# A change to a kernel

A Trainium2 kernel in raw Bass. Each change is traced through the code before it is run; then its result is given, and at the end why.

## The inputs

From the reference program:

~~~python
D_MODEL = 1024
BATCH = 1
SEQ = 1024
DEPTH = 1
DEC_BATCH = 8
DEC_SEQ = 1
PAST_LEN = 8192
PAGE_SIZE = 128
CONV_DIM = D_MODEL // 2
CONV_WIDTH = 31
RET_HEADS = 4
RET_QK_DIM = 128
RET_V_DIM = 256
RET_QK_WIDTH = RET_HEADS * RET_QK_DIM
RET_V_WIDTH = RET_HEADS * RET_V_DIM
RET_CHUNK = 128
FFN_DIM = 4 * D_MODEL
ROPE_BASE = 10000.0
EPS = 1e-6
IN_SIZES = (CONV_DIM, CONV_DIM, RET_QK_WIDTH, RET_QK_WIDTH, RET_V_WIDTH, RET_V_WIDTH, D_MODEL, D_MODEL)
IN_COLS = sum(IN_SIZES)
IN_SPLITS = [int(s) for s in np.cumsum(IN_SIZES)[:-1]]
kernel_name = "gated_conformer_retention_decoder_step"
_drawn_inputs = setup_inputs
def setup_inputs(seed: int = 0) -> dict:
    key = jax.random.key(seed)
    ks = jax.random.split(key, 20)
    f32 = jnp.float32
    def nrm(k, shape, scale):
        return jax.random.normal(k, shape, f32) * scale
    def gain(k, n):
        return 1.0 + nrm(k, (DEPTH, n), 0.02)
    return {
        "x_prompt": nrm(ks[0], (BATCH, SEQ, D_MODEL), 1.0),
        "x_sample": nrm(ks[1], (DEC_BATCH, DEC_SEQ, D_MODEL), 1.0),
        "cache_conv": nrm(ks[2], (DEPTH, DEC_BATCH, CONV_WIDTH - 1, CONV_DIM), 0.5),
        "state_ret": nrm(ks[3], (DEPTH, DEC_BATCH, RET_HEADS, RET_QK_DIM, RET_V_DIM), 0.5),
        "norm_mix_pre": gain(ks[4], D_MODEL),
        "norm_mix_post": gain(ks[5], D_MODEL),
        "w_in": nrm(ks[6], (DEPTH, D_MODEL, IN_COLS), D_MODEL ** -0.5),
        "w_dw": nrm(ks[7], (DEPTH, CONV_WIDTH, CONV_DIM), CONV_WIDTH ** -0.5),
        "b_dw": nrm(ks[8], (DEPTH, CONV_DIM), 0.01),
        "conv_ln_w": gain(ks[9], CONV_DIM),
        "conv_ln_b": nrm(ks[10], (DEPTH, CONV_DIM), 0.01),
        "w_conv_out": nrm(ks[11], (DEPTH, CONV_DIM, D_MODEL), CONV_DIM ** -0.5),
        "w_ret_out": nrm(ks[12], (DEPTH, RET_V_WIDTH, D_MODEL), RET_V_WIDTH ** -0.5),
        "w_o": nrm(ks[13], (DEPTH, D_MODEL, D_MODEL), D_MODEL ** -0.5),
        "norm_ffn_pre": gain(ks[14], D_MODEL),
        "norm_ffn_post": gain(ks[15], D_MODEL),
        "w_ffn_up": nrm(ks[16], (DEPTH, D_MODEL, FFN_DIM), D_MODEL ** -0.5),
        "w_ffn_down": nrm(ks[17], (DEPTH, FFN_DIM, D_MODEL), FFN_DIM ** -0.5),
    }
def setup_inputs(seed=0):
    import zlib
    import numpy as np
    out = dict(_drawn_inputs(seed))
    spreads = {}
    factors = {'norm_mix_post': 3.626,
     'b_dw': 5.328,
     'conv_ln_w': 12.313,
     'conv_ln_b': 23.229,
     'norm_ffn_pre': 12.868,
     'norm_ffn_post': 17.837}
    for name, (base, spread) in spreads.items():
        noise = np.random.default_rng([zlib.crc32(name.encode()), seed]).standard_normal(out[name].shape)
        drawn = base * np.exp(spread * noise) if base else spread * noise
        out[name] = __import__('jax').numpy.asarray(drawn.astype(out[name].dtype))
    for name, factor in factors.items():
        out[name] = (out[name] * factor).astype(out[name].dtype)
    return out
~~~

## The kernel

This version passes the check below. Parts that the changes do not touch are left out, as marked.

~~~python
from contextlib import ExitStack
import numpy as np
import concourse.bass as bass
from concourse import mybir
F32 = mybir.dt.float32
F32R = mybir.dt.float32r
ALU = mybir.AluOpType
ACT = mybir.ActivationFunctionType
P = 128
D_MODEL = 1024
SEQ = 1024
DEC = 8
T = SEQ + DEC
CHUNKS = 3
CH = T // CHUNKS
KT = D_MODEL // P
CONV_DIM = 512
CT = CONV_DIM // P
TAPS = 31
HIST = TAPS - 1
UW = HIST + T
# ... lines 22 to 33 left out
SLOT = SLOT_TILES * P
HT = T // 2
HC = HT // 2
QK = KT // 2
# ... lines 38 to 40 left out
GROUPS = UNITS // QK
UPV = UNITS - DIRECT
NV = UPV + UNITS
STEPS = 7
RAW = 4
HL = 2
SCRATCH = 1024
V_PRE, V_POST, V_FPRE, V_FPOST, V_LNW, V_LNB, V_BDW, NVEC = 0, 8, 16, 24, 32, 36, 40, 44
G_XSTAT = 0
G_U, S_U = 1, 0
XU = 21
OFF = 4 * XU
G_AOUT, S_AOUT = 7, 12
EARLY = KT - 2
G_BO0, S_BO0 = 15, 20
# ... lines 56 to 62 stand in the diff
X_G, X_GA, X_GB = (1, 2, 3, 4), (5, 6, 7, 8), (9, 14, 15, 18)
X_KQ, X_V = ((10, 11), (16, 17)), ((12, 13), (19, 20))
# ... lines 65 to 70 stand in the diff
DEC_LOAD = {1: 0, 4: 1, 7: 2, 10: 3, 14: 4, 17: 5, 21: 6, 24: 7}
DEC_STATE = {3: 0, 6: 1, 9: 2, 13: 3, 16: 4, 20: 5, 23: 6, 27: 7}
DEC_OUT = {4: 0, 9: 1, 11: 2, 14: 3, 18: 4, 21: 5, 25: 6, 30: 7}
DEC_COPY = {x + 1: n for x, n in DEC_OUT.items()}
# ... lines 75 to 92 left out
ORDER = (0, 1, 3, 2, 5, 4, 6)
NSLOT = 264
def build(nc, xT, wseq, vecs, wdwT, cacheT, s_in, rope, mask_d, ident_d,
# ... lines 96 to 102 left out
    with ExitStack() as ctx:
        at = [SCRATCH + 128]
        def place(name, shape, dt=F32, offset=None):
            n = 4 * int(np.prod(shape[1:]))
            off = at[0] if offset is None else offset
            if offset is None:
                at[0] += -(-n // 32) * 32
            return nc.alloc_sbuf_tensor_at(name, list(shape), dt, offset=off), off
# ... lines 111 to 117 left out
        u_ext, a_C1 = place("u_ext", [P, CT, UW])
        q0s, _ = place("q0s", [P, 2, T], F32, a_C1 + 4 * 2128)
        conv, a_C2 = place("conv", [P, CT, T])
        xn_h, a_D = place("xn_h", [P, KT, T], F32R)
        xn_l, a_E = place("xn_l", [P, KT, T], F32R)
        gbuf, a_G = place("gbuf", [P, 4, T])
        raw, _ = place("raw", [P, RAW, SLOT])
        w_h, _ = place("w_h", [P, HL, SLOT], F32R)
        w_l, _ = place("w_l", [P, HL, SLOT], F32R)
        a_Y = a_A + 16 * T
        sx_h, _ = place("sx_h", [P, 3, QK, HT], F32R, a_B)
        sx_l2, _ = place("sx_l2", [P, QK, HT], F32R, a_B + 12 * QK * HT)
        sx_l, _ = place("sx_l", [P, 2, QK, HT], F32R, a_A)
        sx_5, _ = place("sx_5", [P, QK, HT], F32, a_G + 4 * QK * HT)
        wx_h, _ = place("wx_h", [P, SLOT], F32R, a_C0)
        wx_l, _ = place("wx_l", [P, SLOT], F32R, a_C0 + 4 * SLOT)
        wx_x, _ = place("wx_x", [P, SLOT], F32, a_C0 + 8 * SLOT)
        wx_y, _ = place("wx_y", [P, SLOT], F32, a_C0 + 12 * SLOT)
# ... lines 136 to 141 stand in the diff
        cva_l, _ = place("cva_l", [P, CT, T], F32R, a_A)
        gt0, _ = place("gt0", [P, 4, T], F32, a_D)
        gt1, _ = place("gt1", [P, 4, T], F32, a_B + 16 * T)
        gb, _ = place("gb", [P, KT, T], F32, a_D)
        bop_b, _ = place("bop_b", [P, 4, T], F32, a_B)
        bop_a, _ = place("bop_a", [P, 2, T], F32, a_A + 8 * T)
        ma, _ = place("ma", [P, KT, T], F32, a_E)
        mg_h, _ = place("mg_h", [P, KT, T], F32R, a_A)
        mg_l, _ = place("mg_l", [P, KT, T], F32R, a_B)
# ... lines 151 to 154 left out
        wp, _ = place("wp", [P, RAW, SLOT], F32, a_C2)
# ... lines 156 to 173 left out
        mix, _ = place("mix", [P, KT, T], F32, a_D)
        tx_l, _ = place("tx_l", [P, KT, T], F32R, a_D)
        wo_h, _ = place("wo_h", [P, 8, SLOT], F32R, a_E)
        wo_l, _ = place("wo_l", [P, 8, SLOT], F32R, a_E + 32 * SLOT)
# ... lines 178 to 185 left out
        vec, _ = place("vec", [P, NVEC])
# ... lines 187 to 217 left out
        def pset(g, n=CH):
            return ps[:, 3 * (g % 2):3 * (g % 2) + 3, 0:n]
        def pch(g, c):
            return ps[:, 3 * (g % 2) + c, 0:CH]
        def t3(ap):
            return ap.rearrange("p (c n) -> p c n", c=CHUNKS)
# ... lines 224 to 235 left out
        w_hi = sem("w_hi")
        w_split = sem("w_split")
        mm = sem("mm")
        ps_free = [sem("ps_free0"), sem("ps_free1")]
# ... lines 240 to 267 left out
        xs_sum = sem("xs_sum")
        xs_hi = sem("xs_hi")
        xs_lo = sem("xs_lo")
        xw_hi = sem("xw_hi")
        xw_lo = sem("xw_lo")
        xw_op = sem("xw_op")
        xw_pm = sem("xw_pm")
        xe_a = sem("xe_a")
        xe_d = sem("xe_d")
# ... lines 277 to 307 left out
        mg_hi = sem("mg_hi")
        mg_lo = sem("mg_lo")
        xa_ld = sem("xa_ld")
        wo_sq = sem("wo_sq")
        wo_sum = sem("wo_sum")
# ... lines 313 to 357 left out
        def done(slot):
            return slot + 1 + HL
        TAB_LD, CV_LD, STG_LD = 0, 64, 80
        R_X, R_LN, R_ON, R_M, R_F = 0, CHUNKS, CHUNKS + 2, CHUNKS + 14, 2 * CHUNKS + 14
        E_WOB = done(S_WOB - 1)
        E_FFN = E_WOB + 2 * CHUNKS + 2
        HALVES = (slice(0, HT), slice(HT, T))
        KHALVES = (slice(0, QK), slice(QK, KT))
        X_OF = ((0, 0, 0), (0, 1, 0), (1, 0, 1), (1, 1, 1), (1, 1, 0), (1, 0, 0), (0, 1, 1))
# ... lines 367 to 372 left out
        EV_UP_A = {"e1": 1, "e3": 2, "e4": 3, "e7": 4}
        EV_UP_D = {"e2": 1, "e5": 2, "e6a": 3, "e6b": 4}
        EV_DOWN = {"e1": 1, "e2": 2, "e3": 3, "e4": 4, "e5": 5, "e6a": 6, "e6b": 7, "e7": 8}
        def evicted(e, v, name):
            if v < UPV and name in EV_UP_A:
                e.wait_ge(ev_a, 4 * v + EV_UP_A[name])
            elif v < UPV:
# ... lines 380 to 382 left out
        def pair(n):
            return ps[:, 2 * n:2 * n + 2, 0:HC]
        def two(ap):
            return ap.rearrange("p (s n) -> p s n", s=2)
        def raw_loads(v):
            return 16 * ((S_FAST + OFF) // RAW + v)
# ... lines 389 to 397 stand in the diff
        EV_X_A = {"e1": 1, "e4": 2, "e3": 3, "e7": 4}
        EV_X_D = {"e2": 1, "e6": 2, "e5": 3}
        def x_done(v, k):
            return 2 * (STEPS * v + k) + 2
        def x_evicted(e, v, name):
            if name in EV_X_A:
                e.wait_ge(xe_a, 4 * v + EV_X_A[name])
            else:
                e.wait_ge(xe_d, 3 * v + EV_X_D[name])
# ... lines 407 to 420 left out
                tiles = vv[p][:, m:m + 2, :]
            return tiles[:, r // 2, :].rearrange("p (a n) -> p a n", a=2)[:, r % 2:r % 2 + n, :]
        def rope_rows(p, o):
            if p == 0:
# ... lines 425 to 430 stand in the diff
            if i in (2, 3, 4):
                if part == 0:
                    return sx_h[:, i - 2, kk, cols]
                return sx_l2[:, kk, cols] if i == 2 else sx_l[:, i - 3, kk, cols]
# ... lines 435 to 440 stand in the diff
        def turn(v, j):
            return 7 * (v - X_RET) + j
        def hq_rows(u, a, b):
            k = slice(a % 4, a % 4 + b - a)
# ... lines 445 to 450 left out
            return (stg_a if b <= 4 else stg_b)[:, k, HT:T]
# ... lines 452 to 469 left out
        def quad_lo(e, i, src, ks=slice(0, QK)):
            x, kh, th = X_OF[i]
            hi, lo = (t[:, KHALVES[kh], HALVES[th]][:, ks, :] for t in ((fx_h, fx_l), (tx_h, tx_l))[x])
            return e.tensor_tensor(lo, src[:, ks, :], hi.bitcast(F32), ALU.subtract)
        def taken(e, g, shift=0):
            e.wait_ge(ps_free[g % 2], shift + (g // 2 + 1))
# ... lines 476 to 487 left out
        def _(sp):
# ... lines 489 to 496 left out
            for n in range(RAW, 2 * RAW):
                sp.dma_start(raw[:, n % RAW, :], wseq[n]).then_inc(raw_ld[n % RAW], 16)
            sp.dma_start(x_in[:, :, 2 * CH:T], xT[:, :, 2 * CH:T]).then_inc(x2_ld, 16)
            sp.dma_start(hist[:], cacheT).then_inc(wdw_ld, 16)
            for n in range(2 * RAW, U_SLOTS):
                sp.wait_ge(w_split, n - RAW + 1)
                sp.dma_start(raw[:, n % RAW, :], wseq[n]).then_inc(raw_ld[n % RAW], 16)
            def unit_weights(v):
                n = U_SLOTS + RAW * v
                if v == 0:
                    for s in range(RAW):
                        sp.wait_ge(w_split, U_SLOTS - RAW + s + 1)
                        sp.dma_start(raw[:, s, :], wseq[n + s]).then_inc(raw_ld[s], 16)
                    return
                sp.wait_ge(xw_op, 4 * (v - 1) + 3)
                sp.wait_ge(xw_lo, STEPS * (v - 1) + 1)
                sp.dma_start(raw[:, 0, :], wseq[n]).then_inc(raw_ld[0], 16)
                sp.wait_ge(xw_op, 4 * (v - 1) + 4)
                sp.wait_ge(xw_lo, STEPS * (v - 1) + 3)
# ... lines 516 to 519 left out
                sp.wait_ge(xw_lo, STEPS * (v - 1) + 6)
                sp.dma_start(raw[:, 3, :], wseq[n + 3]).then_inc(raw_ld[3], 16)
            def rope_tables_in(p, o):
                for c in range(4):
                    if p == 0 and o == 0 and c == 0:
                        sp.wait_ge(cv_out, 32)
                    elif p == 1 and o == 0 and c == 0:
                        sp.wait_ge(cvh_st, 16 * CT)
                        sp.wait_ge(cv_lo, CT)
                    elif p == 1 and o == 0 and c == 3:
                        sp.wait_ge(rp_st, 16)
                    elif o == 1:
                        sp.wait_ge(rope_p, 8 * p + c + 1)
                    sp.dma_start(rtab[c][:], rope[p, 1 - o, c]).then_inc(piece_ld[c], 16)
            def gate_store(v):
# ... lines 535 to 537 left out
                else:
                    sp.wait_ge(xg_sg, 1 + 3 * len(X_G) + 2 * (n - len(X_G)) + (1 if v == X_GB[3] else 2))
                    x_evicted(sp, v, "e7")
                sp.dma_start(gscr[2 * n:2 * n + 2].rearrange("m p (t n) -> p m t n", t=2),
# ... lines 542 to 547 stand in the diff
            for v in range(XU):
                unit_weights(v + 1)
                if v == X_KQ[0][0] - 1:
                    rope_tables_in(0, 0)
# ... lines 552 to 557 left out
            last = XU - 1
            sp.wait_ge(cvh_st, 16 * CT)
            sp.wait_ge(cvl_st, 16 * CT)
            sp.wait_ge(xw_pm, x_done(last, 2))
# ... lines 562 to 565 left out
            sp.wait_ge(xw_pm, x_done(last, 3))
            for j in range(2):
                sp.dma_start(cva_h[:, j, :].bitcast(F32), cscr[0, j]).then_inc(piece_ld[j], 16)
            sp.wait_ge(xw_pm, x_done(last, 5))
# ... lines 570 to 579 left out
            sp.wait_ge(xw_pm, x_done(last, 6))
# ... lines 581 to 613 left out
            def load_quads(g, i):
                x, kh, th = X_OF[i]
# ... lines 616 to 700 left out
        def _(pool):
            pool.memset(zero[:], 0.0).then_inc(z_init, 1)
            pool.wait_ge(z_init, 1)
            def split(s, n, loads, used, hi=None, lo=None):
                hi = w_h[:, s % HL, :] if hi is None else hi
                lo = w_l[:, s % HL, :] if lo is None else lo
                pool.wait_ge(raw_ld[s], loads)
                if used is not None:
                    pool.wait_ge(mm, used)
                pool.tensor_tensor(hi, raw[:, s, :], zero[:, 0:1].broadcast_to([P, SLOT]), ALU.add
                                   ).then_inc(w_hi, 1)
                pool.wait_ge(w_hi, n + 1)
                pool.tensor_tensor(lo, raw[:, s, :], hi.bitcast(F32), ALU.subtract).then_inc(w_split, 1)
# ... lines 714 to 727 left out
            def x_sums(half):
                ks = slice(2 * half, 2 * half + 2)
# ... lines 730 to 732 left out
            def x_sum(k):
# ... lines 734 to 737 left out
                else:
                    pool.wait_ge(xs_sum, half + 1)
                    pool.tensor_tensor(f12, f22, f12, ALU.subtract).then_inc(xs_sum, 1)
            def unit_sum(v, n):
                if n == 0:
                    pool.wait_ge(raw_ld[0], x_loads(v))
                    pool.wait_ge(raw_ld[2], x_loads(v))
                    if v:
                        pool.wait_ge(xw_lo, STEPS * v)
                    pool.tensor_tensor(wx_y[:], raw[:, 0, :], raw[:, 2, :], ALU.subtract).then_inc(xw_op, 1)
                elif n == 1:
                    pool.wait_ge(raw_ld[3], x_loads(v))
                    pool.tensor_tensor(wx_x[:], raw[:, 2, :], raw[:, 3, :], ALU.add).then_inc(xw_op, 1)
                elif n == 2:
                    pool.wait_ge(xw_op, 4 * v + 2)
                    pool.tensor_tensor(raw[:, 2, :], wx_x[:], raw[:, 0, :], ALU.subtract).then_inc(xw_op, 1)
                else:
                    pool.wait_ge(xw_op, 4 * v + 3)
                    pool.wait_ge(xw_lo, STEPS * v + 4)
                    pool.tensor_tensor(wx_y[:], raw[:, 1, :], raw[:, 2, :], ALU.subtract).then_inc(xw_op, 1)
# ... lines 758 to 770 left out
            def unit_low(v, k):
                q = STEPS * v + k
                src = (raw[:, 0, :], raw[:, 1, :], wx_y[:], raw[:, 2, :], raw[:, 3, :], wx_x[:], wx_y[:])[ORDER[k]]
                hi, lo = XRINGS[q % RING]
                pool.wait_ge(xw_hi, q + 1)
                pool.tensor_tensor(lo, src, hi.bitcast(F32), ALU.subtract).then_inc(xw_lo, 1)
            for v in range(XU):
# ... lines 778 to 780 left out
                if v:
                    unit_sum(v, 1)
                unit_low(v, 1)
                if v:
                    unit_sum(v, 2)
                unit_low(v, 2)
                unit_low(v, 3)
                if v == 0:
                    unit_low(0, 4)
                unit_sum(v, 3)
                if v:
                    unit_low(v, 4)
                unit_low(v, 5)
                unit_low(v, 6)
            def product_add(e):
# ... lines 796 to 812 stand in the diff
                cs = slice(c * CH, (c + 1) * CH)
                pool.wait_ge(m_sc, 2 * c + 2)
                pool.tensor_tensor(h_res[:, 4:8, cs], mix[:, 4:8, cs], h_res[:, 4:8, cs], ALU.add
                                   ).then_inc(h_pool, 1)
# ... lines 817 to 819 left out
            split(2, S_FFN + 2, std_loads(S_FFN + 2), None, w2_h[:], w2_l[:])
            split(3, S_FFN + 3, std_loads(S_FFN + 3), None, w3_h[:], w3_l[:])
# ... lines 822 to 824 left out
            for j, (hi, lo) in enumerate(((w_h[:, 0, :], w_l[:, 0, :]), (w_h[:, 1, :], w_l[:, 1, :]),
                                          (w2_h[:], w2_l[:]), (w3_h[:], w3_l[:]))):
                n = S_FFN + 4 + j
                pool.wait_ge(w_hi, n + 1)
                pool.tensor_tensor(lo, raw[:, j, :], hi.bitcast(F32), ALU.subtract).then_inc(w_split, 1)
            def low(v, i):
                q = STEPS * v + i
                src = (raw[:, 0, :], raw[:, 1, :], sum_y[:], raw[:, 2, :], raw[:, 3, :], sum_x[:], sum_y[:])[i]
                hi, lo = RINGS[q % RING]
                pool.wait_ge(q_hi, q + 1)
                pool.tensor_tensor(lo, src, hi.bitcast(F32), ALU.subtract).then_inc(q_lo, 1)
# ... lines 836 to 838 left out
            for t in range(2):
# ... lines 840 to 842 left out
                for m in range(YD, KT):
# ... lines 844 to 847 left out
                    pool.tensor_tensor(f, f, stg_b[:, m - QK, HALVES[1 - t]], ALU.add).then_inc(y_pool, 1)
        @block.tensor
        def _(pe):
# ... lines 851 to 853 left out
            pe.sem_inc(mm, HL)
            pe.sem_inc(ret_b, 1)
# ... lines 856 to 862 left out
            def group8(g, slot, xs, gshift=0, sshift=0, between=None, before=None):
                free_set(pe, g, gshift)
                for half in range(2):
                    pe.wait_ge(w_split, sshift + (slot + half + 1))
                    for sub in range(SLOT_TILES):
                        k = SLOT_TILES * half + sub
                        if before:
                            before(k)
                        out = tile_mms((slot + half) % HL, sub, xs, k, g, k == 0, k == KT - 1)
                        if sub == SLOT_TILES - 1:
                            out.then_inc(mm, 1)
                        if between:
                            between(k)
# ... lines 876 to 944 left out
            def ln_stat(t):
                for s in range(2):
                    at_ = t * HT + s * HC
# ... lines 948 to 985 left out
            def decode_out(p, b, bank, col):
                pe.wait_ge(s_new, b + NRC * p + 2)
                for h in range(2):
                    for e in range(2):
                        at_ = col + 2 * h + e
# ... lines 991 to 994 left out
            def out_stat(p, i):
# ... lines 996 to 998 left out
                elif i == 1:
# ... lines 1000 to 1004 left out
            def decode_bank(x):
                v, j = X_RET + x // 7, x % 7
                return XBANKS[v if j > 1 else v - 1][1]
# ... lines 1008 to 1020 stand in the diff
                        pe.wait_ge(dec_cp, max(read) + 1)
                elif k == 4:
                    x_evicted(pe, v, "e4")
                elif k == 5:
                    x_evicted(pe, v, "e3")
                elif k == 6:
                    x_evicted(pe, v, "e6")
            def unit_product(v, k):
                q = STEPS * v + k
                i = ORDER[k]
                a, b, c = XBANKS[v]
                n = (a, b, c, a, c, a, a)[i]
# ... lines 1033 to 1044 stand in the diff
            def unit_turn(v, j):
                x = turn(v, j)
                y = turn(v, j) + 7 * (X_RET - X_KQ[0][0])
                if y == 5:
# ... lines 1049 to 1074 left out
                if x in DEC_OUT:
# ... lines 1076 to 1079 left out
                    decode_out(0, n, 2 * decode_bank(x), HC + 2 + 4 * n).then_inc(dec_o, 1)
# ... lines 1081 to 1085 left out
            for c in range(NRC):
# ... lines 1087 to 1090 left out
                pe.wait_ge(w_split, slot + 1)
# ... lines 1092 to 1128 left out
                last.then_inc(mm, 1)
            def b_part(g, slot, half, first, last, between=None):
                pe.wait_ge(w_split, slot + 1)
# ... lines 1132 to 1138 left out
                out.then_inc(mm, 1)
# ... lines 1140 to 1157 left out
                b_part(G_BO1 + e, S_BO1 + e, 1, True, True)
            MG = (mg_h, mg_l)
            def merged(k):
                pe.wait_ge(mg_hi, k + 1)
# ... lines 1162 to 1169 stand in the diff
                    pe.wait_ge(on_n, 12)
                if c == 2:
                    pe.wait_ge(m_sc, 2)
                pe.matmul(ps[:, 6 + c % 2, 0:CH], ones[:], gbuf[:, 3, c * CH:(c + 1) * CH],
                          start=True, stop=True).then_inc(m_st, 1)
            for c in range(CHUNKS):
# ... lines 1176 to 1181 stand in the diff
                            if c == 0 and k % SLOT_TILES == 0:
                                pe.wait_ge(w_split, S_WOB + slot + 1)
                            for n, (a, b) in enumerate(PARTS):
                                sub = k % SLOT_TILES
                                out = pe.matmul(pch(g, m), (wo_h, wo_l)[a][:, slot, sub * P:(sub + 1) * P],
                                                MG[b][:, k, c * CH:(c + 1) * CH],
                                                start=(k == 0 and n == 0), stop=(k == KT - 1 and n == 2))
                    out.then_inc(mm, 1)
# ... lines 1190 to 1198 left out
            for c, j in ((0, 0), (1, 0), (0, 1), (1, 1), (2, 0), (2, 1)):
# ... lines 1200 to 1202 left out
                for k in range(KT):
                    if c == 0 and k % SLOT_TILES == 0:
                        pe.wait_ge(w_split, S_FFN + 2 * j + k // SLOT_TILES + 1)
# ... lines 1206 to 1209 left out
                if c == 2:
                    out.then_inc(mm, 1)
                if (c, j) == (0, 0):
                    mix_stat(2)
            for j in range(2):
                g = G_FFN + 2 + j
                free_set(pe, g)
                for half in range(2):
                    pe.wait_ge(w_split, S_FFN + 4 + 2 * j + half + 1)
# ... lines 1219 to 1221 left out
                    out.then_inc(mm, 1)
# ... lines 1223 to 1242 left out
            def product(v, i, between=None):
# ... lines 1244 to 1246 left out
                x, kh, th = X_OF[i]
# ... lines 1248 to 1255 left out
                for s in range(2):
                    if s == 0 or i == 6:
                        bank_ready(v, i, s)
                    for kk in range(QK):
                        for m, (wa, xb) in enumerate(PARTS):
                            at_ = th * HT + s * HC
# ... lines 1262 to 1268 left out
            def h_stat(t):
# ... lines 1270 to 1273 left out
                for s in range(2):
                    at_ = t * HT + s * HC
# ... lines 1276 to 1302 left out
        def _(act):
# ... lines 1304 to 1329 left out
            def weight_hi(n):
                act.wait_ge(raw_ld[n % RAW], 16 * (n // RAW))
                if n >= 2 * RAW:
                    act.wait_ge(mm, done(n - RAW) if n < 2 * RAW + HL else done(n - HL))
                hi = wc_h if n in (6, 7) else w_h
                act.activation(hi[:, n % HL, :], raw[:, n % RAW, :], ACT.Copy).then_inc(w_hi, 1)
            def u_gate(j):
                g = G_U + 2 * j
                if j:
                    act.wait_ge(mm, done(S_U + 4 * j + 1))
# ... lines 1340 to 1342 left out
                act.activation(t3(sgt[:]), pset(g), ACT.Sigmoid).then_inc(ps_free[g % 2], 1)
# ... lines 1344 to 1346 left out
            def x_operand_hi(i):
                if i == 5:
                    act.wait_ge(mm, done(U_SLOTS - 1))
                    act.activation(xn_h[:, 0:QK, HALVES[1]], sx_5[:], ACT.Copy).then_inc(xs_hi, 1)
                    return
                act.wait_ge(xs_sum, 2 * i)
                if i == 2:
                    act.wait_ge(x_st, CHUNKS)
                src = x_in[:, KHALVES[i > 2], HALVES[i < 4]]
                act.activation(sx_h[:, i - 2], src, ACT.Copy).then_inc(xs_hi, 1)
# ... lines 1357 to 1383 left out
            weight_hi(9)
            x_operand_hi(2)
            weight_hi(10)
            u_gate(2)
# ... lines 1388 to 1398 stand in the diff
                if i in (0, 1, 4):
                    act.wait_ge(raw_ld[min(i, 3)], x_loads(v))
                else:
                    act.wait_ge(xw_op, 4 * v + {2: 1, 5: 2, 3: 3, 6: 4}[i])
                src = (raw[:, 0, :], raw[:, 1, :], wx_y[:], raw[:, 2, :], raw[:, 3, :], wx_x[:], wx_y[:])[i]
                act.activation(XRINGS[q % RING][0], src, ACT.Copy).then_inc(xw_hi, 1)
# ... lines 1405 to 1408 left out
            def v_decode_out(p):
                act.wait_ge(vs_T, p + 1)
                act.activation(v_bc[0:DEC], ps[0:DEC, 7, :], ACT.Copy).then_inc(vs_cp, 1)
                act.wait_ge(vs_cp, p + 1)
                act.dma_start(vscr[p], v_bc[0:DEC]).then_inc(vs_st, 16)
            def ln_square(j):
# ... lines 1415 to 1418 left out
                act.activation(u_ext[:, min(j, 1), 0:T], conv[:, j, :], ACT.Square).then_inc(ln_sq, 1)
            def ln_high(n):
                act.wait_ge(ln_sum, 3 * n + 3)
                act.activation(ln_h[:], u_ext[:, 0, 0:T], ACT.Copy).then_inc(stat_hi, 1)
# ... lines 1423 to 1425 left out
            def silu_gate(j):
# ... lines 1427 to 1432 left out
                act.activation(silu[:], conv[:, j, :], ACT.Sigmoid, bias=vec[:, V_LNB + j:V_LNB + j + 1],
                               scale=vec[:, V_LNW + j:V_LNW + j + 1]).then_inc(ln_sg, 1)
            def silu_hi(j):
                act.wait_ge(ln_y, j + 1)
                act.activation(cvq_h[:], conv[:, j, :], ACT.Copy).then_inc(cv_hi, 1)
# ... lines 1438 to 1442 left out
            def chunk_values(p, c):
                act.wait_ge(ret_a, c + NRC * p + 1)
                act.activation(vt_b[:], B7.rearrange("p (a n) -> p a n", a=4), ACT.Copy).then_inc(vt_rdy, 1)
            def chunk_output(p, c):
                act.wait_ge(ret_b, c + NRC * p + 2)
                act.activation(vv[p][:, :, c * RC:(c + 1) * RC], B6.rearrange("p (a n) -> p a n", a=4),
                               ACT.Copy).then_inc(o_out, 1)
# ... lines 1450 to 1531 left out
            def rope_place(p, o, half):
# ... lines 1533 to 1535 left out
                act.activation(qk[p][64:128, m + 1, cs], qk[p][64:128, m, cs], ACT.Copy).then_inc(rope_x, 1)
                act.activation(qk[p][0:64, m + 1, cs], x[64:128, 1, cs], ACT.Copy)
                act.wait_ge(rope_x, n + 1)
                act.activation(qk[p][64:128, m, cs], x[0:64, 1, cs], ACT.Copy).then_inc(rope_done, 1)
            RAW_READ = {X_V[0][1]: 1, X_V[1][0]: 5, X_V[1][1]: 7}
            def unit_out(v):
                a, b, c = XBANKS[v]
                act.wait_ge(xw_pm, x_done(v, 0))
# ... lines 1544 to 1547 left out
                if v == 1:
                    act.wait_ge(xs_lo, 4)
# ... lines 1550 to 1557 left out
                act.activation(two(x_row(v, 0)), pair(a), ACT.Copy).then_inc(xe_a, 1)
# ... lines 1559 to 1573 left out
                if v - 1 in X_G:
                    x_evicted(act, v - 1, "e7")
                    sig_rows(v - 1, 1, 1)
                act.wait_ge(xw_pm, x_done(v, 2))
                act.activation(two(x_row(v, 2)), pair(a), ACT.Copy).then_inc(xe_a, 1)
                unit_high(v, 5)
                unit_turn(v, 2)
                act.wait_ge(xw_pm, x_done(v, 3))
                if v in RAW_READ:
                    act.wait_ge(rope_done, RAW_READ[v] + 1)
                act.activation(two(x_row(v, 3)), pair(c), ACT.Copy).then_inc(xe_a, 1)
                unit_high(v, 6)
                if v in X_GATES and v != X_GB[3]:
                    x_evicted(act, v, "e2")
                    sig_rows(v, 0, 1)
                if v == X_U:
# ... lines 1590 to 1598 stand in the diff
                    act.activation(two(x_row(v, 1)), pair(a), ACT.Sigmoid).then_inc(xe_a, 1)
# ... lines 1600 to 1606 stand in the diff
            x_operand_hi(5)
            for v in range(XU):
                unit_out(v)
            act.wait_ge(rope_done, 8)
            for name in ("e2", "e6", "e5"):
                x_evicted(act, XU - 1, name)
# ... lines 1613 to 1626 left out
            taken(act, G_AOUT + NRC - 1)
# ... lines 1628 to 1636 left out
                if i + 2 < 2 * CHUNKS:
                    norm_square(1, i + 2)
            for t in range(4):
                head_hi(1, t)
# ... lines 1641 to 1658 stand in the diff
                act.wait_ge(mm, E_WOB + j + 1)
                act.wait_ge(wo_sum, 5 + j if j < 2 else 6 + 2 * (j - 1))
                banks = ps[:, 3 * (g % 2):3 * (g % 2) + 2, 0:CH]
                act.activation(gbuf[:, 1 + half, 0:2 * CH].rearrange("p (a n) -> p a n", a=2), banks,
                               ACT.Square).then_inc(wo_sq, 1)
                for m in range(2):
# ... lines 1665 to 1671 stand in the diff
            def fx_hi_part(c):
                for k in range(KT):
                    if k == 0:
                        act.wait_ge(h_dve, c + 1)
                    if k == 4:
                        act.wait_ge(h_pool, c + 1)
                    act.activation(fx_h[:, k, c * CH:(c + 1) * CH], h_res[:, k, c * CH:(c + 1) * CH],
                                   ACT.Copy, scale=vec[:, V_FPRE + k:V_FPRE + k + 1]).then_inc(fx_hi, 1)
# ... lines 1680 to 1689 left out
            def scaled_h(ks, a, b):
                for k in ks:
                    act.activation(mix[:, k, a:b], h_res[:, k, a:b], ACT.Copy,
                                   scale=vec[:, V_FPRE + k:V_FPRE + k + 1]).then_inc(f_sc, 1)
# ... lines 1694 to 1697 left out
            def direct_out(u, t, ev):
                g = G_FFN + 2 * u + t
                rows = hq_g[:, 2 * t:2 * t + 2, :].rearrange("p a n -> p (a n)")
                act.wait_ge(mm, ev)
                act.activation(t3(rows), pset(g), ACT.Relu).then_inc(ps_free[g % 2], 1)
# ... lines 1703 to 1705 left out
                act.activation(rows, rows, ACT.Square).then_inc(sq_u, 1)
            def quad_hi(i, src):
                x, kh, th = X_OF[i]
                return act.activation(((fx_h, tx_h)[x])[:, KHALVES[kh], HALVES[th]], src, ACT.Copy)
            def direct_hi(t):
                act.wait_ge(mm, E_FFN - 1 + t)
                for j in (2 * t, 2 * t + 1):
                    n = S_FFN + 4 + j
                    act.wait_ge(raw_ld[j], std_loads(n))
                    act.activation(DIRECT_W[j][0], raw[:, j, :], ACT.Copy).then_inc(w_hi, 1)
# ... lines 1716 to 1719 left out
            act.wait_ge(mm, E_WOB + 6)
            for i in range(2, 6):
                kh, th = X_OF[i][1:]
                act.wait_ge(t_fa, 4)
                act.wait_ge(t_f, min(i, 4))
                quad_hi(i, mix[:, KHALVES[kh], HALVES[th]]).then_inc(t_hi, 1)
            def high(v, i):
# ... lines 1727 to 1735 left out
                src = (raw[:, 0, :], raw[:, 1, :], sum_y[:], raw[:, 2, :], raw[:, 3, :], sum_x[:], sum_y[:])[i]
# ... lines 1737 to 1902 left out
        def _(dve):
# ... lines 1904 to 2038 left out
            def x_operand_lo(i):
# ... lines 2040 to 2046 left out
                src = x_in[:, KHALVES[i > 2], HALVES[i < 4]]
# ... lines 2048 to 2062 left out
            def u_unit_out():
# ... lines 2064 to 2066 left out
                for t in range(2):
                    at_ = HIST + t * HT
# ... lines 2069 to 2181 left out
            def unit_turn(v, j):
# ... lines 2183 to 2237 left out
                if x in DEC_COPY:
                    n = DEC_COPY[x]
                    at_ = x - 1
# ... lines 2241 to 2251 left out
            for v in range(XU):
# ... lines 2253 to 2256 left out
                row = two(x_row(v, 0))
# ... lines 2258 to 2262 left out
                row = two(x_row(v, 3))
# ... lines 2264 to 2267 left out
                row = two(x_row(v, 2))
# ... lines 2269 to 2287 left out
            def product_gate(e):
                dve.wait_ge(mm, done(S_BO0 + e))
# ... lines 2290 to 2292 left out
                dve.tensor_tensor(t3(gated(e)), pset(G_BO0 + e), t3(gb[:, KT - EARLY + e, :]), ALU.mult
                                  ).then_inc(ps_free[(G_BO0 + e) % 2], 1)
# ... lines 2295 to 2322 left out
            def merge(m):
                g, slot = (G_BOH + m, S_BOH + 2 + m) if m < 2 else (G_BO1 + m - 2, S_BO1 + m - 2)
                dve.wait_ge(mm, done(slot))
# ... lines 2326 to 2330 left out
                dve.tensor_tensor(t3(gbuf[:, 1, :]), pset(g), t3(gb[:, m, :]), ALU.mult
                                  ).then_inc(ps_free[g % 2], 1)
                taken(dve, g)
                dve.tensor_tensor(ma[:, m, :], ma[:, m, :], gbuf[:, 1, :], ALU.add).then_inc(mg_rdy, 1)
            def merged_lo(m):
                dve.wait_ge(mg_hi, m + 1)
                dve.tensor_tensor(mg_l[:, m, :], ma[:, m, :], mg_h[:, m, :].bitcast(F32), ALU.subtract
                                  ).then_inc(mg_lo, 1)
            for m in range(KT):
                merge(m)
                if m:
# ... lines 2342 to 2352 stand in the diff
                    dve.wait_ge(wo_sum, 6 + 4 * c + 2 * half + m)
                    dve.tensor_tensor(gbuf[:, 3, c * CH:(c + 1) * CH], gbuf[:, 3, c * CH:(c + 1) * CH],
                                      gbuf[:, 1 + half, m * CH:(m + 1) * CH], ALU.add).then_inc(wo_sum, 1)
            def m_norm(c):
                cs = slice(c * CH, (c + 1) * CH)
                dve.wait_ge(rms_rs, R_M + c + 1)
                for half in (1, 0):
                    t = mix[:, 4 * half:4 * half + 4, cs]
# ... lines 2361 to 2363 left out
                dve.tensor_tensor(h_res[:, 0:4, cs], mix[:, 0:4, cs], h_res[:, 0:4, cs], ALU.add).then_inc(h_dve, 1)
            def fx_lo_part(c):
                cs = slice(c * CH, (c + 1) * CH)
                for k in range(KT):
                    dve.wait_ge(fx_hi, c * KT + k + 1)
                    dve.scalar_tensor_tensor(fx_l[:, k, cs], h_res[:, k, cs], vec[:, V_FPRE + k:V_FPRE + k + 1],
                                             fx_h[:, k, cs].bitcast(F32), ALU.mult, ALU.subtract).then_inc(fx_lo, 1)
# ... lines 2371 to 2383 left out
            def operand_sums(a, b, done_):
                F11, F12, F21, F22 = (mix[:, KHALVES[h], t * HT + a:t * HT + b] for h in range(2) for t in range(2))
                dve.tensor_tensor(F11, F12, F11, ALU.subtract).then_inc(done_, 1)
                dve.tensor_tensor(F12, F22, F12, ALU.subtract).then_inc(done_, 1)
                dve.wait_ge(done_, 1)
                dve.tensor_tensor(F22, F22, F11, ALU.subtract).then_inc(done_, 1)
                dve.wait_ge(done_, 3)
                dve.tensor_tensor(F21, F21, F22, ALU.subtract).then_inc(done_, 1)
# ... lines 2392 to 2394 left out
            dve.wait_ge(w_split, S_FFN + 5)
            dve.wait_ge(t_fa, 4)
            operand_sums(2 * CH - HT, HT, t_f)
            def hidden_sums(u):
                def row(a):
# ... lines 2400 to 2405 left out
                dve.tensor_tensor(row(7), row(1), row(0), ALU.subtract).then_inc(t_u, 1)
                dve.tensor_tensor(row(4), row(3), row(1), ALU.subtract).then_inc(t_u, 1)
# ... lines 2408 to 2412 left out
            for i in range(2, 6):
                kh, th = X_OF[i][1:]
# ... lines 2415 to 2616 left out
    half = DK // 2
# ... lines 2618 to 2621 left out
    place = np.where(np.arange(T) < SEQ, np.arange(T) % RC + 1, 0)
# ... lines 2623 to 2649 left out
        half = DK // 2
# ... lines 2651 to 2735 left out
~~~

## The check

Each version is built for the chip and then run in the instruction-level simulator with its race detector on. The run must end, and the outputs must be finite and agree with the reference within bounds. A version can fail by a data race, a semaphore race, a deadlock, NaN or inf, wrong values, a read of memory that it has not written, or a refusal by the build. The simulator fills memory that was never written with NaN and refuses most reads of bytes that still belong to an earlier tile.

## Change 1, to the kernel above

~~~diff
--- before.py
+++ after.py
@@ -56,7 +56,8 @@
 G_BOH, S_BOH = G_BO0 + EARLY, S_BO0 + EARLY
 G_BO1, S_BO1 = G_BOH + 2, S_BOH + 4
 G_WO, S_WO = 29, 36
-G_WOB, S_WOB = 33, 44
+G_WOB, S_WOB = 32, 44
+X_O, S_O = XU, S_WO + 4
 G_FFN, S_FFN = 39, 52
 S_FAST = S_FFN + 4 * DIRECT
 X_U = 0
@@ -65,6 +66,7 @@
 X_GATES = X_G + X_GA + X_GB
 X_RET = 14
 U_SLOTS = 12
+O_LO = {3: 5, 2: 6, 5: 7, 4: 9}
 OPERAND_AT = {2: 1, 3: 2, 5: 3, 4: 4}
 RET_A = {1: 0, 3: 1, 6: 2, 8: 3, 11: 4, 13: 5, 16: 6, 18: 7}
 RET_B = {2: 0, 4: 1, 7: 2, 9: 3, 12: 4, 14: 5, 17: 6, 19: 7}
@@ -136,6 +138,11 @@
         gst, _ = place("gst", [P, 8, HT], F32, a_G)
         gst_c, _ = place("gst_c", [P, 8, HT], F32, a_C1)
         sgm, _ = place("sgm", [P, 8, HT], F32, a_Y)
+        o_hi = {i: place(f"o_hi{i}", [P, QK, HT], F32R, at_)[0]
+                for i, at_ in ((2, a_C1), (3, a_C1 + 16 * T), (5, a_D + 16 * T))}
+        o_lo = {i: place(f"o_lo{i}", [P, QK, HT], F32R, at_)[0]
+                for i, at_ in ((2, a_C1 + 8 * T), (3, a_C1 + 24 * T), (5, a_D + 24 * T))}
+        o_hi[4], o_lo[4] = o_hi[3], o_lo[3]
         silu, _ = place("silu", [P, T], F32, a_Q)
         cvq_h, _ = place("cvq_h", [P, T], F32R, a_Q)
         cva_h, _ = place("cva_h", [P, CT, T], F32R, a_B)
@@ -389,9 +396,9 @@
         def std_loads(n):
             return 16 * ((n + OFF) // RAW)
         def x_loads(v):
-            return 16 * (U_SLOTS // RAW + v)
+            return 16 * (U_SLOTS // RAW + v) if v < XU else std_loads(S_O)
         XBANKS = [(2, 1, 0)]
-        while len(XBANKS) < XU:
+        while len(XBANKS) < XU + 1:
             a_, b_, c_ = XBANKS[-1]
             XBANKS.append((c_, a_, b_))
         XRINGS = ((w_h[:, 0, :], w_l[:, 0, :]), (wx_h[:], wx_l[:]), (w_h[:, 1, :], w_l[:, 1, :]))
@@ -425,6 +432,8 @@
                 return q0s[:] if o else v0[:, 2:4, :]
             return v1[:, 2 * o:2 * o + 2, :]
         def x_row(v, r):
+            if v == X_O:
+                return mix[:, 2 + r // 2, HALVES[r % 2]]
             return x_rows(v, r, 1).rearrange("p a n -> p (a n)")
         def x_operand(i, part, kk, s):
             cols = slice(s * HC, (s + 1) * HC)
@@ -435,6 +444,12 @@
             kh, th = {0: (0, 0), 1: (1, 0), 5: (0, 1), 6: (1, 1)}[i]
             at_ = th * HT + s * HC
             return (xn_h, xn_l)[part][:, QK * kh + kk, at_:at_ + HC]
+        def o_operand(i, part, kk, s):
+            if i in o_hi:
+                return (o_hi, o_lo)[part][i][:, kk, s * HC:(s + 1) * HC]
+            kh, th = {0: (0, 0), 1: (1, 0), 6: (1, 1)}[i]
+            at_ = th * HT + s * HC
+            return (mg_h, mg_l)[part][:, QK * kh + kk, at_:at_ + HC]
         def gate_stored(e, v):
             n = X_GATES.index(v)
             e.wait_ge(xg_st[v % 2], 16 * (n // 2 + 1))
@@ -542,6 +557,14 @@
                              x_rows(v, 0, 4).rearrange("p (m t) n -> p m t n", m=2)).then_inc(xg_st[v % 2], 16)
             def std_weights(a, b):
                 for n in range(a, b):
+                    if n == S_O + RAW:
+                        sp.wait_ge(xw_op, 4 * X_O + 3)
+                        sp.wait_ge(xw_lo, STEPS * X_O + 1)
+                    elif n == S_O + RAW + 1:
+                        sp.wait_ge(xw_op, 4 * X_O + 4)
+                        sp.wait_ge(xw_lo, STEPS * X_O + 3)
+                    elif n == S_O + RAW + 3:
+                        sp.wait_ge(xw_lo, STEPS * X_O + 6)
                     sp.wait_ge(w_split, n - RAW + 1)
                     sp.dma_start(raw[:, n % RAW, :], wseq[OFF + n]).then_inc(raw_ld[n % RAW], 16)
             unit_weights(0)
@@ -796,17 +819,29 @@
                 taken(pool, G_BO0 + e)
                 m = KT - EARLY + e
                 pool.tensor_tensor(ma[:, m, :], ma[:, m, :], gated(e), ALU.add).then_inc(bo_ad, 1)
-            for n in range(S_AOUT, S_WOB):
+            for n in range(S_AOUT, S_O):
                 if n < S_AOUT + HL:
                     pool.wait_ge(xw_pm, 2 * (STEPS * XU - HL + n - S_AOUT) + 2)
                 split(n % RAW, n, std_loads(n), n + 1)
                 if n in PRODUCT_ADD:
                     product_add(PRODUCT_ADD[n])
+            for n in range(3):
+                unit_sum(X_O, n)
+            for k in range(4):
+                unit_low(X_O, k)
+            pool.sem_inc(w_hi, RAW)
+            pool.sem_inc(w_split, RAW)
+            unit_sum(X_O, 3)
+            for k in range(4, STEPS):
+                unit_low(X_O, k)
             pool.wait_ge(mg_hi, KT)
             pool.wait_ge(mg_lo, KT)
+            pool.wait_ge(xs_hi, 9)
+            pool.wait_ge(xs_lo, 9)
             for j in range(8):
                 n = S_WOB + j
-                split(j % RAW, n, std_loads(n), E_WOB - 3, wo_h[:, j, :], wo_l[:, j, :])
+                split(j % RAW, n, std_loads(n), None, wo_h[:, j, :], wo_l[:, j, :])
+            pool.wait_ge(xw_pm, x_done(X_O, 6))
             for j in range(HL):
                 split(j, S_FFN + j, std_loads(S_FFN + j), E_WOB - 1 + j)
             def add_x(c):
@@ -1008,13 +1043,15 @@
             def unit_bank(v, k):
                 if v == 0 and k < 2:
                     taken(pe, G_U + 4 + k)
+                elif v == X_O and k < 2:
+                    taken(pe, G_WO + k)
                 elif k == 0:
                     x_evicted(pe, v - 1, "e5")
                 elif k == 1:
                     x_evicted(pe, v - 1, "e7")
                 elif k == 2:
                     x_evicted(pe, v, "e1")
-                elif k == 3 and v:
+                elif k == 3 and 0 < v < XU:
                     x_evicted(pe, v - 1, "e2")
                     read = [n for x, n in DEC_OUT.items() if x <= turn(v, 1)]
                     if read:
@@ -1033,12 +1070,14 @@
                 pe.wait_ge(xw_lo, q + 1)
                 if v == 0 and 2 <= i <= 5:
                     pe.wait_ge(xs_lo, OPERAND_AT[i])
+                if v == X_O and 2 <= i <= 5:
+                    pe.wait_ge(xs_lo, O_LO[i])
                 unit_bank(v, k)
                 for s in range(2):
                     for kk in range(QK):
                         for m, (wa, xb) in enumerate(PARTS):
                             out = pe.matmul(ps[:, 2 * n + s, 0:HC], XRINGS[q % RING][wa][:, kk * P:(kk + 1) * P],
-                                            x_operand(i, xb, kk, s),
+                                            (o_operand if v == X_O else x_operand)(i, xb, kk, s),
                                             start=(i < 3 and kk == 0 and m == 0), stop=(kk == QK - 1 and m == 2),
                                             skip_group_check=True)
                     out.then_inc(xw_pm, 1)
@@ -1162,8 +1201,10 @@
                 pe.wait_ge(mg_lo, k + 1)
             group8(G_WO, S_WO, MG, before=merged)
             group8(G_WO + 1, S_WO + 2, MG)
-            group8(G_WO + 2, S_WO + 4, MG)
-            group8(G_WO + 3, S_WO + 6, MG)
+            for k in range(STEPS):
+                unit_product(X_O, k)
+            pe.sem_inc(mm, RAW)
+            pe.sem_inc(ps_free[(G_WO + 2) % 2], 1)
             def mix_stat(c):
                 pe.wait_ge(wo_sum, 6 + 4 * (c + 1))
                 if c == 0:
@@ -1176,6 +1217,8 @@
                 for half in range(2):
                     g = G_WOB + 2 * c + half
                     free_set(pe, g)
+                    if c == 0:
+                        x_evicted(pe, X_O, ("e5", "e7")[half])
                     for m in range(2):
                         for k in range(KT):
                             slot = 4 * half + 2 * m + k // SLOT_TILES
@@ -1388,11 +1431,11 @@
             weight_hi(11)
             x_operand_hi(3)
             def unit_high(v, k):
-                if v >= XU:
-                    return
                 q = STEPS * v + k
                 if q in (0, 2):
                     act.wait_ge(mm, done(U_SLOTS - HL + q // 2))
+                elif v == X_O and k in (0, 2):
+                    act.wait_ge(mm, done(S_O - HL + k // 2))
                 elif q >= RING:
                     act.wait_ge(xw_pm, 2 * (q - RING) + 2)
                 i = ORDER[k]
@@ -1590,9 +1633,11 @@
                     x_evicted(act, v, "e2")
                     act.activation(x_row(v, 0), x_row(v, 0), ACT.Sigmoid).then_inc(xg_sg, 1)
                 unit_turn(v, 3)
-                unit_high(v + 1, 0)
+                if v + 1 < XU:
+                    unit_high(v + 1, 0)
                 unit_turn(v, 4)
-                unit_high(v + 1, 1)
+                if v + 1 < XU:
+                    unit_high(v + 1, 1)
                 unit_turn(v, 5)
                 act.wait_ge(xw_pm, x_done(v, 6))
                 if v in (X_U,) + X_GA + X_GB[:3]:
@@ -1600,7 +1645,8 @@
                 else:
                     act.activation(two(x_row(v, 1)), pair(a), ACT.Copy).then_inc(xe_a, 1)
                 unit_turn(v, 6)
-                unit_high(v + 1, 2)
+                if v + 1 < XU:
+                    unit_high(v + 1, 2)
             unit_high(0, 0)
             unit_high(0, 1)
             unit_high(0, 2)
@@ -1641,18 +1687,52 @@
             for m in range(KT):
                 act.wait_ge(mg_rdy, m + 2)
                 act.activation(mg_h[:, m, :], ma[:, m, :], ACT.Copy).then_inc(mg_hi, 1)
-            act.wait_ge(mm, done(S_WO - 1))
+            act.preload_act_table_set("natural_log_exp_and_others")
+            def o_high(i, ks=slice(0, QK)):
+                act.wait_ge(xs_sum, {5: 9, 2: 10, 3: 11, 4: 12}[i])
+                src = ma[:, KHALVES[i in (3, 4)], HALVES[i != 4 and i != 5]]
+                act.activation(o_hi[i][:, ks, :], src[:, ks, :], ACT.Copy).then_inc(xs_hi, 1)
+            def wo_out(u):
+                g = G_WO + u
+                act.wait_ge(mm, done(S_WO + 2 * u + 1))
+                act.wait_ge(wo_sum, 1)
+                act.activation(t3(gbuf[:, 1 + u, :]), pset(g), ACT.Square).then_inc(wo_sq, 1)
+                act.activation(t3(mix[:, u, :]), pset(g), ACT.Copy,
+                               scale=vec[:, V_POST + u:V_POST + u + 1]).then_inc(ps_free[g % 2], 1)
+            def o_copy(r, k, n):
+                act.wait_ge(xw_pm, x_done(X_O, k))
+                act.activation(two(x_row(X_O, r)), pair(n), ACT.Copy).then_inc(xe_a, 1)
+            def o_square(u):
+                act.wait_ge(wo_sum, 2 + u)
+                act.activation(gbuf[:, 1 + u, :], mix[:, 2 + u, :], ACT.Square).then_inc(wo_sq, 1)
+                act.wait_ge(wo_sq, 3 + u)
+                act.activation(mix[:, 2 + u, :], mix[:, 2 + u, :], ACT.Copy,
+                               scale=vec[:, V_POST + 2 + u:V_POST + 3 + u])
+            a, b, c = XBANKS[X_O]
+            wo_out(0)
+            o_high(3)
+            o_high(2)
+            o_high(5)
+            unit_high(X_O, 0)
+            unit_high(X_O, 1)
+            wo_out(1)
+            unit_high(X_O, 2)
+            o_copy(0, 0, a)
+            unit_high(X_O, 3)
+            unit_high(X_O, 4)
+            o_copy(2, 2, a)
+            o_high(4, slice(0, 2))
+            o_high(4, slice(2, 4))
+            unit_high(X_O, 5)
+            o_copy(3, 3, c)
+            unit_high(X_O, 6)
+            act.wait_ge(xw_pm, x_done(X_O, 5))
             act.dma_start(h_res[:], xT).then_inc(xa_ld, 16)
-            act.preload_act_table_set("natural_log_exp_and_others")
-            with act.Fori(0, 2) as i:
-                for u in range(2):
-                    g = G_WO + u
-                    act.wait_ge(mm, i * 4 + done(S_WO + 2 * u + 1))
-                    act.wait_ge(wo_sum, i * 2 + (u + 1))
-                    act.activation(t3(gbuf[:, 1 + u, :]), pset(g), ACT.Square).then_inc(wo_sq, 1)
-                    act.activation(t3(mix[:, bass.ds(i * 2 + u, 1), :].rearrange("p a n -> p (a n)")),
-                                   pset(g), ACT.Copy,
-                                   scale=vec[:, bass.ds(i * 2 + (V_POST + u), 1)]).then_inc(ps_free[g % 2], 1)
+            o_copy(1, 6, a)
+            for name in ("e2", "e6", "e5", "e7"):
+                x_evicted(act, X_O, name)
+            for u in range(2):
+                o_square(u)
             def wob_out(c, half):
                 j = 2 * c + half
                 g = G_WOB + j
@@ -1665,7 +1745,7 @@
                     k = 4 + 2 * half + m
                     out = act.activation(mix[:, k, c * CH:(c + 1) * CH], pch(g, m), ACT.Copy,
                                          scale=vec[:, V_POST + k:V_POST + k + 1])
-                out.then_inc(ps_free[g % 2], 1)
+                out.then_inc(ps_free[g % 2], 2 if (c, half) == (2, 0) else 1)
             def m_rms(c):
                 act.wait_ge(m_st, c + 1)
                 rsqrt_mean(ps[:, 6 + c % 2, 0:CH], D_MODEL, R_M + c + 1)
@@ -2342,11 +2422,44 @@
                     merged_lo(m - 1)
             merged_lo(KT - 1)
             dve.memset(gbuf[:, 3, :], 0.0).then_inc(wo_sum, 1)
-            with dve.Fori(0, 2) as i:
-                for u in range(2):
-                    dve.wait_ge(wo_sq, i * 2 + (u + 1))
-                    dve.wait_ge(wo_sum, i * 2 + (u + 2))
-                    dve.tensor_tensor(gbuf[:, 3, :], gbuf[:, 3, :], gbuf[:, 1 + u, :], ALU.add).then_inc(wo_sum, 1)
+            def wo_add(n):
+                dve.wait_ge(wo_sq, n + 1)
+                dve.wait_ge(wo_sum, n + 1)
+                dve.tensor_tensor(gbuf[:, 3, :], gbuf[:, 3, :], gbuf[:, 1 + n % 2, :], ALU.add).then_inc(wo_sum, 1)
+            def o_low(i, ks=slice(0, QK)):
+                dve.wait_ge(xs_hi, O_LO[i] if ks.start else {3: 5, 2: 6, 5: 7, 4: 8}[i])
+                src = ma[:, KHALVES[i in (3, 4)], HALVES[i != 4 and i != 5]]
+                dve.tensor_tensor(o_lo[i][:, ks, :], src[:, ks, :], o_hi[i][:, ks, :].bitcast(F32), ALU.subtract
+                                  ).then_inc(xs_lo, 1)
+            def o_add(r, k, n, copied):
+                dve.wait_ge(xw_pm, x_done(X_O, k))
+                x_evicted(dve, X_O, copied)
+                row = two(x_row(X_O, r))
+                dve.tensor_tensor(row, pair(n), row, ALU.add).then_inc(xe_d, 1)
+            F11, F12, F21, F22 = (ma[:, KHALVES[h], HALVES[t]] for h in range(2) for t in range(2))
+            dve.wait_ge(mg_hi, KT)
+            dve.wait_ge(mg_lo, KT)
+            dve.tensor_tensor(F11, F12, F11, ALU.subtract).then_inc(xs_sum, 1)
+            dve.wait_ge(xs_sum, 9)
+            dve.tensor_tensor(F12, F22, F12, ALU.subtract).then_inc(xs_sum, 1)
+            dve.wait_ge(xs_sum, 10)
+            dve.tensor_tensor(F22, F22, F11, ALU.subtract).then_inc(xs_sum, 1)
+            dve.wait_ge(xs_sum, 11)
+            dve.tensor_tensor(F21, F21, F22, ALU.subtract).then_inc(xs_sum, 1)
+            wo_add(0)
+            o_low(3)
+            o_low(2)
+            o_low(5)
+            wo_add(1)
+            a, b, c = XBANKS[X_O]
+            o_add(0, 1, b, "e1")
+            dve.wait_ge(xw_pm, x_done(X_O, 2))
+            o_low(4, slice(0, 2))
+            o_low(4, slice(2, 4))
+            o_add(3, 4, a, "e3")
+            o_add(2, 5, c, "e4")
+            wo_add(2)
+            wo_add(3)
             def wob_sum(c, half):
                 dve.wait_ge(wo_sq, 4 + 2 * c + half + 1)
                 for m in range(2):
~~~

### Trace

1. Hunks in order.
- Constants: `G_WOB` 33 to 32, `X_O = 21`, `S_O = 40`, new `O_LO`.
- Tiles: `o_hi`/`o_lo` for 2 and 3 at `a_C1`, for 5 at `a_D + 16T`; 4 shares 3.
- `x_loads(21)`, a 22nd `XBANKS` entry, `x_row` into `mix[2:4]`, `o_operand`.
- SP: extra waits before slots 44, 45, 47.
- Pool: slots 40..43 become a seven-product unit; `w_hi` and `w_split` gain 4 by `sem_inc`; the `wo_h` splits wait on `xs_hi` and `xs_lo` 9.
- PE: `unit_bank` cases, unit 21, `mm` plus 4, `ps_free[1]` plus 1, waits on e5 and e7.
- ACT: `wo_out`, `o_high`, `o_copy`, `o_square`, the `h_res` load moved, one release of 2.
- DVE: the `Fori` of four adds becomes `wo_add(0..3)`; operand sums, `o_low`, `o_add` are new.

2. Space. T=1032, HT=516; each operand tile is 4*516*4 = 8256 bytes = 8T. From `a_C1` four of them reach 33024, while `u_ext` (16992) plus `conv` (16512) is 33504. At `a_D + 16T` two end at 32T, the end of `xn_h`. No new allocation grows.

3. Operands. Does the in-place algebra match `X_OF`? F11=F12-F11 feeds i=5 (k half 0, T half 0), F12=F22-F12 feeds 2 (0,1), F22=F22-F11 feeds 3 (1,1), F21=F21-F22 feeds 4 (1,0). `KHALVES[i in (3, 4)]`, `HALVES[i != 4 and i != 5]` selects the same quarters. The old slots 40..43, read two per output tile as k halves, are A11, A12, A21, A22, the order `unit_sum` uses. The algebra closes.

4. Operand counts. `x_operand_hi` waits `xs_sum` up to 8, and the DVE sums give 9..12. `OPERAND_AT` ends at 4, so the new highs and lows are 5, 6, 7, 8, 9. The two halves of operand 4 come after `x_done(X_O, 2)`, the last read of operand 3, on both engines. `wo_h`, at `a_E` over `ma`, waits for 9 on both. Closed.

5. Weights and rings. `x_loads(21)` = 16*((40+84)//4) = 496, equal to `std_loads` for 40..43. q=147 takes ring 0 (`w_h[0]`) after `done(38)`; q=148 takes `wx_h`; q=149 takes `w_h[1]` after `done(39)`. q=150 waits `xw_pm` 296, product 147. Slot 44 overwrites `raw[0]` after `xw_op` 87 and `xw_lo` 148; slot 47 after `xw_lo` 153, and k=5 (i=4) is the last reader of `raw[3]`. The `w_split` `sem_inc` follows `unit_low(X_O, 2)`, whose high waited `done(39)`, hence after `w_split` reached 40. Other tenants of `a_C0` in this phase are in omitted lines.

6. Banks. `XBANKS[21]` is (2,1,0): a = banks 4,5, b = 2,3, c = 0,1. Group 29 used 3..5 and group 30 used 0..2. k=0 waits `taken(29)`, k=1 `taken(30)`; k=2 waits e1, k=4 e4, k=5 e3, k=6 e6. ACT raises e1, e4, e3, e7 and DVE e2, e6, e5 in table order. Group 32 (banks 0,1) waits e5 and group 33 (banks 3,4) waits e7. Closed.

7. Does the skipped group number break `ps_free`? `ps_free[1]` goes to 15 at group 29, to 16 by `sem_inc` (after `taken(29)` on PE), then 17, 18, 19 at groups 33, 35, 37. `ps_free[0]` is 16 at 30, 17, 18, then 20 through `2 if (c, half) == (2, 0)`, standing for 36 and 38. Groups 39 and 40 then find 19 and 20. The body of `free_set` is omitted; these totals fit a wait for the group two back.

8. Now `wo_sum`. The removed DVE lines were `dve.wait_ge(wo_sum, i * 2 + (u + 2))` directly after `dve.memset(gbuf[:, 3, :], 0.0).then_inc(wo_sum, 1)`. The first add waited for 2, yet the memset gives only 1 and the adds come later. The base before the first add must therefore be 2, with one increment in lines left out. Is that confirmed? Adds take 2 to 6; the unchanged `wob_sum(0,0)` waits `6 + 4 * c + 2 * half + m` = 6, `wob_out(0,1)` waits `5 + j` = 6, and `mix_stat(0)` waits 10 = 6+4. With base 1 the passing code would stop at its first add. The extra increment is real and the diff does not remove it.

9. The new wait is `dve.wait_ge(wo_sum, n + 1)`. With base 2:
- `wo_add(0)` waits 1, leaves 3.
- `wo_add(1)` waits 2, already met before `wo_add(0)` finishes.
- `wo_add(2)` waits 3, met by `wo_add(0)` alone, leaves 5.
- `wo_add(3)` waits 4, met by adds 0 and 1, before `wo_add(2)` finishes.
The old waits were 2, 3, 4, 5, each the completion of the preceding write of `gbuf[:, 3, :]`.

10. Does another chain order adds 0 and 1? Between them stand `o_low(3)`, `o_low(2)`, `o_low(5)`, waiting on `xs_hi` 5..7 from ACT. `wo_add(1)` also waits `wo_sq` 2, from ACT's `wo_out(1)`, which needs `mm` for slot 39 and `wo_sum` 1. Neither depends on `wo_add(0)` finishing. Adds 2 and 3 are adjacent: `wo_sq` 4 comes from `o_square(1)`, which waits `wo_sum` 3 and so never needs add 2. The Trainium skill, on the Vector engine's DRAIN, says that the flush does not make a same-engine read-after-write safe and that a semaphore is needed. Each add reads and writes all of `gbuf[:, 3, :]`.

11. Is the memset exposed too? `wo_add(0)` may pass on the hidden increment, but the `xs_sum` 9..11 waits lie between, on later DVE work, so it is better covered. `o_square(0)` waits 2 rather than 3 for the read of `gbuf[1]`, but it follows `x_evicted` on e2, e6, e5, which DVE raises after `wo_add(0)` and `wo_add(1)`; that reuse is covered.

12. Is it a hang instead? No wait on `wo_sum` is higher than before and totals still reach 6, so none of them starves. `h_res` is loaded after `x_done(X_O, 5)`, the last product from the `a_C1` tiles; its placement is omitted.

13. Ranking. The missing order between accumulations into `gbuf[:, 3, :]` comes first and exists on every schedule, since the threshold is one low; the pair of adds 2 and 3 has nothing between. The detector should report it as unordered accesses to one SBUF range. A semaphore complaint about `wo_sum` is a lesser possibility, as the place of the hidden increment is omitted. Forecast: a data race on the running sum of squares.

Verdict before the run: it fails with a data race (chance of passing: 14 in 100).

### Result

The version failed with a data race.

~~~text
RaceCondition: Single-core race (core 0)
READ(gbuf_58) without proper synchronization with prior op WRITE(gbuf_58) which is DVE instruction #746, but this READ is only synchronized with DVE instructions through #744.
Prior Instruction I-19066 : DVE TensorTensor wait:S[wo_sum]>=1 out=[dt.float32@gbuf_58_set+3096:[[4128, 128], [1, 1032]]] in=[dt.float32@gbuf_58_set+3096:[[4128, 128], [1, 1032]], dt.float32@gbuf_58_set+1032:[[4128, 128], [1, 1032]]] op=AluOpType.add  update:S[wo_sum]++1
Current Instruction I-19075 : DVE TensorTensor wait:S[wo_sum]>=2 out=[dt.float32@gbuf_58_set+3096:[[4128, 128], [1, 1032]]] in=[dt.float32@gbuf_58_set+3096:[[4128, 128], [1, 1032]], dt.float32@gbuf_58_set+2064:[[4128, 128], [1, 1032]]] op=AluOpType.add  update:S[wo_sum]++1
~~~

## Why change 1 failed

Another version passed the same check. Against the failing version:

~~~diff
--- before.py
+++ after.py
@@ -1703,7 +1703,7 @@
                 act.wait_ge(xw_pm, x_done(X_O, k))
                 act.activation(two(x_row(X_O, r)), pair(n), ACT.Copy).then_inc(xe_a, 1)
             def o_square(u):
-                act.wait_ge(wo_sum, 2 + u)
+                act.wait_ge(wo_sum, 3 + u)
                 act.activation(gbuf[:, 1 + u, :], mix[:, 2 + u, :], ACT.Square).then_inc(wo_sq, 1)
                 act.wait_ge(wo_sq, 3 + u)
                 act.activation(mix[:, 2 + u, :], mix[:, 2 + u, :], ACT.Copy,
@@ -2424,7 +2424,7 @@
             dve.memset(gbuf[:, 3, :], 0.0).then_inc(wo_sum, 1)
             def wo_add(n):
                 dve.wait_ge(wo_sq, n + 1)
-                dve.wait_ge(wo_sum, n + 1)
+                dve.wait_ge(wo_sum, n + 2)
                 dve.tensor_tensor(gbuf[:, 3, :], gbuf[:, 3, :], gbuf[:, 1 + n % 2, :], ALU.add).then_inc(wo_sum, 1)
             def o_low(i, ks=slice(0, QK)):
                 dve.wait_ge(xs_hi, O_LO[i] if ks.start else {3: 5, 2: 6, 5: 7, 4: 8}[i])
~~~

The message names `wo_add(0)` (wait `wo_sum` 1, reads `gbuf` at +1032) and `wo_add(1)` (wait 2, reads at +2064). Both read and write `gbuf[:, 3, :]`. The removed loop waited `i * 2 + (u + 2)`, that is 2 to 5. Those values mean that `wo_sum` already holds 1 beside the memset's increment; the line that gives it is left out. So `wo_sum` is 2 before the first add, and `dve.wait_ge(wo_sum, n + 1)` with n = 1 asks for 2, which the memset and the unseen increment supply. `wo_add(0)` raises it to 3, and nothing makes `wo_add(1)` wait for that. The checker reports the read as synchronized only through DVE #744, while the write is #746.

The repair's `n + 2` asks for 3 and restores the order, a cure. `3 + u` in `o_square` restores the matching count for reuse of `gbuf[:, 1 + u, :]`.

The Trainium skill, on VectorE's DRAIN, says that the flush does not make a same-engine read-after-write safe, but that one intervening DVE op removed the stale read. Three `o_low` calls stand between adds 0 and 1. Adds 2 and 3 have nothing between and the same low threshold, so a chip could read the tail of the sum stale there; not run.

The trace in hindsight. Steps 8 to 10 decided it: base 2 from the old waits, then thresholds one low. The base rests on a left-out line; the reported race agrees with it.

Step 11 is not contradicted by the run. In `o_square`, `wo_sum` 2 and 3 alone prove no more than the base and `wo_add(0)`, but ACT also waits for `xe_d` from `o_add` calls that DVE runs after `wo_add(0)` and `wo_add(1)`. The message counts DVE instructions "through #744", and it names no race between the memset and `wo_add(0)`, which fits the cover that step 11 claims from later DVE work. The passing version raises the two waits to 3 and 4, which states the order directly.

Still open: omitted tenants of `a_C0` and `free_set`; the passing run found nothing there.

To carry over. When a semaphore chain that orders in-place adds on VectorE is unrolled from a loop, recompute each threshold for the first and later trips against the old ones, counting the increments made before the chain starts.
